# A change to a kernel

A Trainium2 kernel in raw Bass. Each change is traced through the code before it is run; then its result is given, and at the end why.

## The inputs

From the reference program:

~~~python
D_MODEL = 1024
BATCH = 1
SEQ = 256
DEPTH = 2
DEC_BATCH = 8
DEC_SEQ = 4
PAST_LEN = 256
PAGE_SIZE = 128
N_HEADS = 8
HEAD_DIM = D_MODEL // N_HEADS
IDX_HEADS = 8
IDX_DIM = 64
IDX_TOPK = 256
IDX_QBLOCK = 64
ATTN_SCALE = HEAD_DIM ** -0.5
ATTN_SPLITS = (N_HEADS * HEAD_DIM,
               2 * N_HEADS * HEAD_DIM,
               3 * N_HEADS * HEAD_DIM,
               3 * N_HEADS * HEAD_DIM + IDX_HEADS * IDX_DIM,
               3 * N_HEADS * HEAD_DIM + IDX_HEADS * IDX_DIM + IDX_DIM)
ATTN_IN = 3 * N_HEADS * HEAD_DIM + IDX_HEADS * IDX_DIM + IDX_DIM + IDX_HEADS
GM_CHUNK = 128
GM_WIDTH = D_MODEL
GM_GROUPS = 8
GM_GROUP_DIM = GM_WIDTH // GM_GROUPS
D_FF = 2816
N_EXPERTS = 8
TOP_K_EXPERTS = 2
D_FF_EXPERT = 3584
N_ATTN_LAYERS = (DEPTH + 1) // 2
N_GMLP_LAYERS = DEPTH // 2
EPS = 1e-6
NEG = -1e30
kernel_name = 'dsa_gmlp_hybrid_step'
~~~

The reference program's inputs, by name, type and shape:

~~~text
x_prompt: float32 [1, 256, 1024]
x_sample: float32 [8, 4, 1024]
cache_k: float32 [1, 20, 128, 8, 128]
cache_v: float32 [1, 20, 128, 8, 128]
cache_kidx: float32 [1, 20, 128, 64]
page_table: int32 [8, 2]
norm_mix: float32 [2, 1024]
norm_ffn: float32 [2, 1024]
attn_w_in: float32 [1, 1024, 3656]
attn_g_q: float32 [1, 128]
attn_g_k: float32 [1, 128]
attn_g_kidx: float32 [1, 64]
attn_w_out: float32 [1, 1024, 1024]
gm_w_in: float32 [1, 1024, 2048]
gm_ln_g: float32 [1, 1024]
gm_ln_b: float32 [1, 1024]
gm_w_s: float32 [1, 8, 128, 128]
gm_b_s: float32 [1, 8, 128]
gm_w_out: float32 [1, 1024, 1024]
ffn_w_gate: float32 [1, 1024, 2816]
ffn_w_up: float32 [1, 1024, 2816]
ffn_w_down: float32 [1, 2816, 1024]
moe_w_router: float32 [1, 1024, 8]
moe_w_gate: float32 [1, 8, 1024, 3584]
moe_w_up: float32 [1, 8, 1024, 3584]
moe_w_down: float32 [1, 8, 3584, 1024]
~~~

## The kernel

This version passes the check below. Parts that the changes do not touch are left out, as marked.

~~~python
# ... lines 1 to 3 stand in the diff
from concourse.alu_op_type import AluOpType as ALU
F32 = mybir.dt.float32
F32R = mybir.dt.float32r
I32 = mybir.dt.int32
ACT = mybir.ActivationFunctionType
AX = mybir.AxisListType
P = 128
D = 1024
KD = D // P
NP = 256
NSEQ, TS = 8, 4
NS = NSEQ * TS
T = NP + NS
ROWS = [P, P, NS]
H, HD = 8, 128
IH, ID = 8, 64
PAST = 256
PAGES = PAST // P
WS = PAST + TS
# ... lines 23 to 25 left out
E = 8
CH = 512
NCH = DFE // CH
SLOT = KD * CH
RING = 7
EPS = 1e-6
NEG = -1e30
MARK = -3e38
MARKED = -2e38
# ... lines 35 to 39 left out
WRING = 4
# ... lines 41 to 53 left out
class Bank:
# ... lines 55 to 57 left out
    def add(self, name, consumer):
        self.index[name] = len(self.order)
        self.order.append(consumer)
    def ap(self, name):
        return self.banks[self.index[name] % len(self.banks)]
    def full(self, name):
        return self.full_sem, self.index[name] + 1
    def freed(self, name):
        n = self.index[name]
        who = self.order[n]
        return self.freed_sem[who], self.order[:n + 1].count(who)
    def free_sem(self, name):
        return self.freed_sem[self.order[self.index[name]]]
    def room(self, engine, name):
        n = self.index[name] - len(self.banks)
        if n >= 0:
            who = self.order[n]
            engine.wait_ge(self.freed_sem[who], self.order[:n + 1].count(who))
def build(nc, a, out):
    ctx = ExitStack()
    def sem(name):
        return ctx.enter_context(nc.semaphore(name))
    def sb(name, shape, dt=F32, stack=None):
        return (stack or ctx).enter_context(nc.sbuf_tensor(name, shape, dt))
    def both(name, shape, stack=None):
# ... lines 83 to 89 stand in the diff
    iota = sb("iota", [P, P])
    epst = sb("epst", [P, 1])
    trunk = ExitStack()
    xT = sb("xT", [P, KD, T], stack=trunk)
    hT, hT_r = both("hT", [P, KD, T], trunk)
    bmask = sb("bmask", [NS, NSEQ], stack=trunk)
    rep4 = sb("rep4", [TS, NS], stack=trunk)
    gT = sb("gT", [P, 35], stack=trunk)
    rt = sb("rt", [P, T], stack=trunk)
    early = ExitStack()
    under = ExitStack()
    hE, hE_r = both("hE", [P, KD, T], under)
    under.close()
    tok = sb("tok", [P, 3, D], stack=early)
    vmask3 = sb("vmask3", [NS, TS, NSEQ], stack=early)
    vmask = sb("vmask", [NS, TS], stack=early)
    selm = sb("selm", [P, 2, NS], stack=early)
    rep32 = sb("rep32", [NS, P], stack=early)
    rep8 = sb("rep8", [IH, P], stack=early)
    small = sb("small", [35, P], stack=early)
    wi = sb("wi", [P, 2, IH], stack=early)
    wiT = sb("wiT", [IH, NS], stack=early)
    selw = sb("selw", [P, 2, NS], stack=early)
    kiT = sb("kiT", [P, T], stack=early)
    kitok = sb("kitok", [P, 3, ID], stack=early)
    sc0 = sb("sc0", [P, P], stack=early)
    sc1 = sb("sc1", [P, NP], stack=early)
    scs = sb("scs", [NS, WS], stack=early)
    m8 = sb("m8", [P, 8], stack=early)
    madd_s = sb("madd_s", [NS, PAST + NS], stack=early)
    madd_t = sb("madd_t", [NS, TS], stack=early)
    maddr = sb("maddr", [P, PAST + NS], stack=early)
# ... lines 122 to 140 stand in the diff
    rt2 = sb("rt2", [P, 2, T], stack=early)
    qkv = ExitStack()
    wde = sb("wde", [P, WRING, 1024], F32R, stack=qkv)
    qkv.close()
# ... lines 145 to 148 left out
    pt_i = sb("pt_i", [1, NSEQ * PAGES], I32, stack=early)
# ... lines 150 to 205 left out
    a_full, a_act, a_dve = sem("a_full"), sem("a_act"), sem("a_dve")
    b_full, b_act, b_dve = sem("b_full"), sem("b_act"), sem("b_dve")
    A = Bank(banks[0:6], a_full, {"act": a_act, "dve": a_dve})
    B = Bank(banks[6:8], b_full, {"act": b_act, "dve": b_dve})
    w_in = [sem(f"w_in{i}") for i in range(RING)]
    x_in = [sem(f"x_in{i}") for i in range(3)]
    par_in, pt_in, kip_in, gm_in, wr_in, ws_in = (sem(n) for n in
# ... lines 213 to 219 stand in the diff
    kt_free, part_used = sem("kt_free"), sem("part_used")
    stored = sem("stored")
    ln_ok, lnroot, ws_ok, wsS_ok = (sem(n) for n in ("ln_ok", "lnroot", "ws_ok", "wsS_ok"))
    mk_ok, mix_ok, ln_bad = (sem(n) for n in ("mk_ok", "mix_ok", "ln_bad"))
    moe_zero, neg_m1, ex_ok, sel_ok, items_ok = (sem(n) for n in ("moe_zero", "neg_m1", "ex_ok", "sel_ok", "items_ok"))
    d_head, d_tail, p_tail, d_used = (sem(n) for n in ("d_head", "d_tail", "p_tail", "d_used"))
    h_head, h_tail, hh_head, hh_tail = (sem(n) for n in ("h_head", "h_tail", "hh_head", "hh_tail"))
    q_head, q_tail, q_used = sem("q_head"), sem("q_tail"), sem("q_used")
    t_full, pg_full, ga_full, sc_full = (sem(n) for n in ("t_full", "pg_full", "ga_full", "sc_full"))
    heTh_ok, xgh_ok, hoh_ok, yh_ok = (sem(n) for n in ("heTh_ok", "xgh_ok", "hoh_ok", "yh_ok"))
    sg_ok, he_ok, heT_ok, xg_ok, pickT_ok, y_ok, pick_ok, sc_ok = (sem(n) for n in
        ("sg_ok", "he_ok", "heT_ok", "xg_ok", "pickT_ok", "y_ok", "pick_ok", "sc_ok"))
    NU = 6
    unit_tile = [0, 0, 1, 1, 1, 1]
# ... lines 234 to 259 stand in the diff
            A.add(("v", m, half), "act")
    for m in range(3):
        for half in range(2):
            A.add(("kt", m, half), "act")
    B.add("st", "act")
    B.add("stn", "act")
    NPG = NSEQ * PAGES
# ... lines 267 to 336 left out
        last = min(4 * i + 3, NFB - 1)
# ... lines 338 to 352 left out
    def w3(name, n=CH, k=KD, ring=ring):
        return ring[slot[name]][:, 0:k * n].rearrange("p (k f) -> p k f", k=k)
# ... lines 355 to 370 left out
    VQ0 = first_of["v", 0]
    FD0, GV0, GU0, GO0 = (first_of[t] for t in (("fd", 0, 0), ("gv", 0), ("gu", 0), ("go", 0)))
    def in_tile(n, ring=ring):
# ... lines 374 to 377 left out
        return w3(tile, width, ring=ring)[:, :, P * q:P * q + P]
# ... lines 379 to 390 left out
    def half_of(g, h, ring=ring):
# ... lines 392 to 406 left out
    x_prompt, x_sample = a["x_prompt"][0], a["x_sample"].rearrange("b t d -> (b t) d")
    n_pool = a["cache_k"].shape[1]
# ... lines 409 to 415 left out
    o_ki = (out["kidx_prompt"][0].rearrange("n s d -> (n s) d"),
# ... lines 417 to 419 left out
    def rows_of(pair, m):
        return pair[0][P * m:P * m + P, :] if m < 2 else pair[1]
    block = ctx.enter_context(nc.Block())
    @block.sync
    def _(sp):
# ... lines 425 to 439 stand in the diff
            elif name == "kiwi":
                t = tile_cols(s, SMALLW)
                sp.dma_start(t[:, :, 0:ID], cols(w_att, KI0, ID)).then_inc(got, 16)
                sp.dma_start(t[:, :, ID:2 * ID], cols(w_att, KI0, ID)).then_inc(got, 16)
                sp.dma_start(t[:, :, 2 * ID:SMALLW], cols(w_att, WI0, IH)).then_inc(got, 16)
            elif name[0] in ("q", "k", "v"):
# ... lines 446 to 454 stand in the diff
                    sp.dma_start(ring[s][:, D * j:D * j + D], src).then_inc(got, 16)
            elif name[0] == "wo":
                sp.dma_start(tile_cols(s, CH), cols(w_o, CH * name[1], CH)).then_inc(got, 16)
            elif name[0] in ("fg", "fu"):
                w = w_fg if name[0] == "fg" else w_fu
                width = min(CH, DFF - CH * name[1])
                sp.dma_start(tile_cols(s, width), cols(w, CH * name[1], width)).then_inc(got, 16)
            elif name[0] == "fd":
                _, half, part = name
                k = min(8, NFB - 8 * part)
                src = w_fd[1024 * part:1024 * part + P * k, CH * half:CH * half + CH]
                sp.dma_start(ring[s][:, 0:k * CH].rearrange("p (k f) -> p k f", k=k),
                             src.rearrange("(k p) f -> p k f", p=P)).then_inc(got, 16)
            elif name[0] in ("gv", "gu"):
                c0 = (D if name[0] == "gv" else 0) + CH * name[1]
                sp.dma_start(tile_cols(s, CH), cols(w_gi, c0, CH)).then_inc(got, 16)
            elif name[0] == "go":
                sp.dma_start(tile_cols(s, CH), cols(w_go, CH * name[1], CH)).then_inc(got, 16)
        def expert_tile(e, g, kind, c):
            s, got = expert_slot(g), w_in[expert_slot(g)]
            if kind != DOWN:
                w = a["moe_w_gate" if kind == GATE else "moe_w_up"][0]
                src = w[bass.ds(e, 1), :, CH * c:CH * c + CH].rearrange("o (k p) f -> p (o k) f", p=P)
                sp.dma_start(tile_cols(s, CH), src).then_inc(got, 16)
# ... lines 479 to 483 left out
        for g, (kind, c) in enumerate(PRO + BODY):
            if g < RING:
                sp.wait_ge(*stream[N0 + g - RING][1])
            else:
                sp.wait_ge(q_used, U0 + 2 * (g - RING + 1))
            expert_tile(c // NCH, g, kind, c % NCH)
        sp.wait_ge(items_ok, 1)
# ... lines 491 to 500 left out
    def _(pool):
        done = [0]
        def link(ins):
            done[0] += 1
            ins.then_inc(pchain, 1)
            pool.wait_ge(pchain, done[0])
# ... lines 507 to 514 left out
        select(ident[:], ALU.not_equal, 1.0, 0, [[-1, P]], 1).then_inc(const, 1)
# ... lines 516 to 522 left out
        for g in range(2):
            select(selm4[:, g, :, :].rearrange("p (b t) h -> p b t h", t=TS), ALU.not_equal, 1.0, P * g,
                   [[-NS, NSEQ], [-1, TS], [-TS, IH]], 1)
        select(rep32[:].rearrange("k (j q) -> k j q", j=4), ALU.not_equal, 1.0, 0, [[0, 4], [-1, NS]], 1)
        select(rep4[:].rearrange("k (b t) -> k b t", t=TS), ALU.not_equal, 1.0, 0, [[0, NSEQ], [-1, TS]], 1)
        select(upper[:], ALU.is_ge, 0.0, -1, [[1, P]], -1)
        select(bmask[:], ALU.is_ge, 0.0, 0, [[-TS, NSEQ]], 1)
        link(select(vmask3[:], ALU.is_ge, 0.0, 0, [[-1, TS], [-TS, NSEQ]], 1))
        select(bmask[:], ALU.is_ge, 0.0, TS - 1, [[TS, NSEQ]], -1)
        select(vmask3[:], ALU.is_ge, 0.0, TS - 1, [[0, TS], [TS, NSEQ]], -1)
# ... lines 533 to 556 stand in the diff
        select(sc1[:], ALU.is_ge, NEG, P, [[-1, NP]], 1).then_inc(masked, 1)
        pool.wait_ge(*A.freed(("wst", 1)))
        select(wsT[:], ALU.is_ge, 0.0, 0, [[0, 8], [1, P]], -1).then_inc(ws_ok, 1)
        pool.wait_ge(*A.freed(("go", KD - 1)))
# ... lines 561 to 564 left out
    def _(act):
        nonlocal N_STORED
        done = [0]
        def link(ins):
            done[0] += 1
            ins.then_inc(achain, 1)
            act.wait_ge(achain, done[0])
        def copy(dst, src):
            return nc.scalar.activation(dst, src, ACT.Copy)
        def store(dst, src):
            nonlocal N_STORED
            N_STORED += 1
            act.dma_start(dst, src).then_inc(stored, 16)
        split = [0]
        def heads_before(stop):
            while split[0] < stop:
                n = split[0]
                act.wait_ge(*arrived_at[quarters[n][0]])
                ahead, first = (WRING, 0) if n < F0 else (WD, F0)
                if n >= first + ahead:
                    act.wait_ge(d_used, n - ahead + 1)
                copy(its_heads(n), in_tile(n)).then_inc(d_head, 1)
                split[0] += 1
        def h_heads(ready, seen, src=hL):
            for c in range(KD):
# ... lines 590 to 621 stand in the diff
                h, r = 2 * p + j, slice(ID * j, ID * j + ID)
# ... lines 623 to 654 stand in the diff
                if n >= 2:
                    act.wait_ge(*B.full(("qkn", n - 2)))
                nc.scalar.activation(sq2[:, n % 2, :], A.ap(("qk", n))[:, 0:T], ACT.Square).then_inc(qsq, 1)
                heads_before(n + 1 + WRING)
            if n >= 1:
                j = n - 1
                act.wait_ge(*B.full(("qkn", j)))
                if j >= 2:
# ... lines 663 to 668 stand in the diff
            for m in range(3):
                r = ROWS[m]
                copy(tok[0:r, m, CH * half:CH * half + CH], A.ap(("v", m, half))[0:r, :]).then_inc(a_act, 1)
        act.wait_ge(*A.freed(("v", 2, 1)))
        for m in range(3):
            store(rows_of(o_v, m), tok[0:ROWS[m], m, :])
        for m in range(3):
            for half in range(2):
                act.wait_ge(*A.full(("kt", m, half)))
                r = ROWS[m]
                copy(ktok[0:r, m, CH * half:CH * half + CH], A.ap(("kt", m, half))[0:r, :]).then_inc(a_act, 1)
# ... lines 680 to 689 left out
        def take_kt(n):
# ... lines 691 to 693 left out
            copy(KT[:, n % 2, 0:4, :], A.ap(("ktr", n, 0))[:].rearrange("p (h s) -> p h s", h=4)).then_inc(a_act, 1)
        take_kt(0)
        for b in range(NSEQ):
# ... lines 697 to 699 left out
            if 1 <= b <= NU:
# ... lines 701 to 704 left out
                copy(PT[:, u % 2, :], A.ap(("pt", u))[:]).then_inc(a_act, 1)
# ... lines 706 to 783 left out
        for m in range(3):
            act.wait_ge(neg_m1, m + 1)
            nc.scalar.activation(ex[0:ROWS[m], m, :], lg[0:ROWS[m], m, 0:E], ACT.Exp,
                                 bias=cden[0:ROWS[m], m, 0:1]).then_inc(ex_ok, 1)
# ... lines 788 to 853 left out
    def _(dve):
        v = nc.vector
        done = [0]
        def link(ins):
            done[0] += 1
            ins.then_inc(chain, 1)
            dve.wait_ge(chain, done[0])
# ... lines 861 to 868 left out
        def h_tail_of(c):
            turned[0] += 1
            dve.wait_ge(h_head, turned[0])
            v.tensor_tensor(hL_r[:, c, :], hL[:, c, :], hT_r[:, c, :].bitcast(F32), ALU.subtract).then_inc(h_tail, 1)
        def norm(n, xt_ready, dst=None):
            if xt_ready:
                dve.wait_ge(*xt_ready)
            v.tensor_tensor(hT[:, 4:8, :], xT[:, 4:8, :], xT[:, 4:8, :], ALU.mult).then_inc(sq_dve, 1)
            dve.wait_ge(*B.freed(("ssq", n)))
            link(v.reciprocal(rt[:], rt[:]))
            for c in range(KD):
                v.scalar_tensor_tensor(out=(hT if dst is None else dst)[:, c, :], in0=xT[:, c, :],
                                       scalar=gT[:, 8 * n + c:8 * n + c + 1],
                                       in1=rt[:], op0=ALU.mult, op1=ALU.mult).then_inc(h_ready, 1)
                if dst is hL and c >= 1:
                    h_tail_of(c - 1)
            if dst is hL:
                h_tail_of(KD - 1)
# ... lines 887 to 900 stand in the diff
                h, r = 2 * p + j, slice(ID * j, ID * j + ID)
# ... lines 902 to 943 stand in the diff
                link(v.max(m8[0:NS, :], scs[:]))
                if last:
                    link(v.memset(m8[0:NS, 1:8], MARK))
                link(v.match_replace(scs[:], m8[0:NS, :], scs[:], MARK))
                yield
            dve.wait_ge(masked, 1)
            for scx in (sc0, sc1):
                for r in range(TOPK_P // 8):
                    link(v.max(m8[:], scx[:]))
                    link(v.match_replace(scx[:], m8[:], scx[:], MARK))
                    yield
            v.tensor_scalar(sc0[:], sc0[:], MARKED, NEG, ALU.is_gt, ALU.mult).then_inc(smask_ok, 1)
            v.tensor_scalar(sc1[:], sc1[:], MARKED, NEG, ALU.is_gt, ALU.mult).then_inc(smask_ok, 1)
            link(v.tensor_scalar(scs[:], scs[:], MARKED, NEG, ALU.is_gt, ALU.mult))
            link(v.tensor_tensor(scs[:, PAST:WS], scs[:, PAST:WS], madd_t[:], ALU.min))
            v.tensor_copy(madd_s[:, 0:PAST], scs[:, 0:PAST])
            link(v.tensor_scalar(scs[:, PAST:WS], scs[:, PAST:WS], NEG, None, ALU.subtract))
            own = madd_s[:, PAST:PAST + NS].rearrange("p (b t) -> p b t", t=TS)
            link(v.tensor_tensor(own, scs[:, PAST:WS].unsqueeze(1).broadcast_to([NS, NSEQ, TS]),
# ... lines 963 to 978 stand in the diff
                next(choosing, None)
        for _ in choosing:
            pass
        def softmax_in(u, rows, nh, w, bank, mask):
            half = sm[0:rows, u % 2, 0:nh * w].rearrange("p (h w) -> p h w", h=nh)
            if u >= 2:
                dve.wait_ge(*A.full(("pt", u - 2) if u - 2 < NU else ("spt", u - 2 - NU)))
            v.tensor_tensor(half, bank[0:rows, 0:nh * w].rearrange("p (h w) -> p h w", h=nh),
                            mask.unsqueeze(1).broadcast_to([rows, nh, w]), ALU.add).then_inc(a_dve, 1)
# ... lines 988 to 993 left out
        def softmax_out(u, rows, nh, w, half):
            dve.wait_ge(exp_ok, u + 1)
            link(v.reciprocal(st[0:rows, 2 * (u % 2) + 1, 4:4 + nh], st[0:rows, 2 * (u % 2) + 1, 0:nh]))
            v.tensor_tensor(half, half, st[0:rows, 2 * (u % 2) + 1, 4:4 + nh].unsqueeze(2).broadcast_to([rows, nh, w]),
                            ALU.mult).then_inc(p_ok, 1)
        def take_kt(n):
# ... lines 1000 to 1002 left out
            v.tensor_copy(KT[:, n % 2, 4:8, :], A.ap(("ktr", n, 1))[:].rearrange("p (h s) -> p h s", h=4))\
             .then_inc(a_dve, 1)
# ... lines 1005 to 1056 left out
        for m in range(3):
# ... lines 1058 to 1064 left out
            ins = v.bn_aggr(mv[0:r, m, 0:2], bn[0:r, m, :])
# ... lines 1066 to 1107 left out
        v.tensor_copy(lg[:, 0:2, 0:E], A.ap("rt")[:, 0:2 * E].rearrange("p (m e) -> p m e", m=2))
        v.tensor_copy(lg[0:NS, 2, 0:E], A.ap("rt")[0:NS, 2 * E:3 * E]).then_inc(a_dve, 1)
        dve.wait_ge(*A.freed("rt"))
        for m in range(3):
# ... lines 1112 to 1116 left out
            ins = v.tensor_scalar(sel[0:r, m, :], wk[0:r, m, 0:E], MARKED, None, ALU.is_lt)
# ... lines 1118 to 1218 left out
    def _(pe):
        mm = nc.tensor.matmul
        tr = nc.tensor.transpose
        def weights(name):
            pe.wait_ge(*arrived_at[name])
        def ssq(n):
            B.room(pe, ("ssq", n))
            pe.wait_ge(sq_act, n + 1)
            pe.wait_ge(sq_dve, n + 1)
            for c in range(KD):
                last = mm(B.ap(("ssq", n))[:, 0:T], ones[:], hT[:, c, :], start=(c == 0), stop=(c == KD - 1))
            last.then_inc(b_full, 1)
        def project(group, tile, col, ready, rhs=hT, k=KD, width=P, ncols=T):
            A.room(pe, group)
            for c in range(k):
                if ready is not None:
                    pe.wait_ge(ready[0], ready[1] + c)
                last = mm(A.ap(group)[0:width, 0:ncols], tile[:, c, col:col + width], rhs[:, c, 0:ncols],
                          start=(c == 0), stop=(c == k - 1))
            last.then_inc(a_full, 1)
# ... lines 1239 to 1244 left out
        def project_split(group, n, tails, ready=None):
# ... lines 1246 to 1248 left out
            for c in range(KD):
                if ready is not None:
                    pe.wait_ge(h_tail, ready + c)
# ... lines 1252 to 1254 left out
            last.then_inc(a_full, 1)
        def to_tokens(group, src, m, half, ready):
# ... lines 1257 to 1261 left out
            last.then_inc(a_full, 1)
        def project_tokens_split(name, half, n0, tails, seen=None):
            for m in range(3):
                A.room(pe, (name, m, half))
            for q in range(QU):
                pe.wait_ge(*its_tails_ready(n0 + q))
                if seen is not None:
                    pe.wait_ge(h_tail, seen + 2 * q + 2)
                w_h, w_l = its_heads(n0 + q), in_tile(n0 + q, ring_r)
                for m in range(3):
# ... lines 1272 to 1277 left out
                    if q == QU - 1:
                        last.then_inc(a_full, 1)
                read.then_inc(d_used, 1)
        start_counters(pe, q_used)
        pe.wait_ge(const, 1)
        pe.wait_ge(par_in, 16 * 8)
        tr(A.ap("par")[:, 0:35], small[:], ident[0:35, 0:35]).then_inc(a_full, 1)
        for m in range(3):
            pe.wait_ge(x_in[m], 16)
        for c in range(KD):
# ... lines 1288 to 1299 stand in the diff
        A.room(pe, "wi")
        for m in range(2):
            for c in range(KD):
                mm(A.ap("wi")[:, IH * m:IH * m + IH], hE[:, c, P * m:P * m + P], kw[:, c, 2 * ID:SMALLW],
                   start=(c == 0), stop=(c == KD - 1))
        for c in range(KD):
            last = mm(A.ap("wi")[0:IH, 64:64 + NS], kw[:, c, 2 * ID:SMALLW], hE[:, c, NP:T],
# ... lines 1307 to 1318 stand in the diff
            for j in range(4):
# ... lines 1320 to 1358 stand in the diff
            mm(B.ap(("qkn", n))[:, 0:T], ones[:], sq2[:, n % 2, :], start=True, stop=True).then_inc(b_full, 1)
        for n in range(16):
# ... lines 1361 to 1366 stand in the diff
        for m in range(3):
            for half in range(2):
                to_tokens(("kt", m, half), kT, m, half, A.freed(("qk", 15)))
        def keys_turn(n):
            weights(("kp", n // 4))
            page = ring[slot[("kp", n // 4)]][:, D * (n % 4):D * (n % 4) + D]
            for q in range(2):
# ... lines 1374 to 1377 left out
                last.then_inc(a_full, 1)
        def keys_dot(n):
            b, pg = n // 2, n % 2
# ... lines 1381 to 1386 left out
            if n == NPG - 1:
                last.then_inc(b_full, 1)
# ... lines 1389 to 1393 left out
        for b in range(NSEQ):
            if b < NU:
# ... lines 1396 to 1400 left out
                last.then_inc(a_full, 1)
# ... lines 1402 to 1661 left out
def kernel(**inputs):
# ... lines 1663 to 1666 left out
    arrays, ins, outs = {}, {}, {}
    for name in INS:
        x = np.ascontiguousarray(inputs[name])
        arrays[f"in_{name}"] = x
        ins[name] = nc.dram_tensor(f"in_{name}", x.shape, mybir.dt.from_np(x.dtype), kind="ExternalInput").ap()
    for name, shape in OUTS.items():
        outs[name] = nc.dram_tensor(f"out_{name}", shape, F32, kind="ExternalOutput").ap()
# ... lines 1674 to 1677 left out
~~~

## The check

Each version is built for the chip and then run in the instruction-level simulator with its race detector on. The run must end, and the outputs must be finite and agree with the reference within bounds. A version can fail by a data race, a semaphore race, a deadlock, NaN or inf, wrong values, a read of memory that it has not written, or a refusal by the build. The simulator fills memory that was never written with NaN and refuses most reads of bytes that still belong to an earlier tile.

## Change 1, to the kernel above

~~~diff
--- before.py
+++ after.py
@@ -1,3 +1,4 @@
+import itertools
 from contextlib import ExitStack
 import concourse.bass as bass
 from concourse import mybir
@@ -83,7 +84,19 @@
         with ExitStack() as under:
             bits12 = sb(name + "_r", shape, F32R, stack=under)
         return sb(name, shape, stack=stack), bits12
-    ring, ring_r = zip(*(both(f"ring{i}", [P, SLOT]) for i in range(RING)))
+    rings = [both(f"ring{i}", [P, SLOT]) for i in range(RING - 2)]
+    idx = ExitStack()
+    qiz = sb("qiz", [P, IH, T], stack=idx)
+    qix = sb("qix", [P, NSEQ, IH, TS], stack=idx)
+    kipT = sb("kipT", [P, NSEQ * PAGES, P], stack=idx)
+    kip = sb("kip", [P, NSEQ * PAGES, 2, ID], stack=idx)
+    kisq = sb("kisq", [P, T], stack=idx)
+    rls = sb("rls", [P, 2, WS], stack=idx)
+    selm4 = sb("selm4", [P, 2, NS, IH], stack=idx)
+    idx.close()
+    assert IH * T + NSEQ * NS + 2 * NSEQ * PAGES * P + T + 2 * WS + 2 * NS * IH <= 2 * SLOT
+    rings += [both(f"ring{i}", [P, SLOT]) for i in range(RING - 2, RING)]
+    ring, ring_r = zip(*rings)
     ident = sb("ident", [P, P])
     ones = sb("ones", [P, P])
     upper = sb("upper", [P, P])
@@ -122,19 +135,12 @@
     big = sb("big", [P, 6 * CH], stack=early)
     rl = big[:].rearrange("p (g c) -> p g c", g=6)
     ktok = big[:].rearrange("p (m c) -> p m c", m=3)
+    kieps = big[:, KD * T:KD * T + T]
+    xin = ktok
+    hN = big[:, 0:KD * T].rearrange("p (k t) -> p k t", k=KD)
     stS = big[:, 0:CH]
     stN = big[0:NS, CH:CH + H * NS]
     sPT = big[:, 2 * CH:2 * CH + 6 * P].rearrange("p (g c) -> p g c", g=2)
-    idx = ExitStack()
-    qiz = sb("qiz", [P, IH, T], stack=idx)
-    qix = sb("qix", [P, NSEQ, IH, TS], stack=idx)
-    kip = sb("kip", [P, NSEQ * PAGES, 2, ID], stack=idx)
-    kipT = sb("kipT", [P, NSEQ * PAGES, P], stack=idx)
-    kip0 = sb("kip0", [P, NSEQ * PAGES, ID], stack=idx)
-    kisq = sb("kisq", [P, T], stack=idx)
-    rls = sb("rls", [P, 2, WS], stack=idx)
-    selm4 = sb("selm4", [P, 2, NS, IH], stack=idx)
-    idx.close()
     qT = sb("qT", [P, H, T], stack=early)
     kT = sb("kT", [P, H, T], stack=early)
     sq2 = sb("sq2", [P, 2, T], stack=early)
@@ -213,7 +219,8 @@
         ("par_in", "pt_in", "kip_in", "gm_in", "wr_in", "ws_in"))
     const, zeros, chain, achain, pchain = (sem(n) for n in ("const", "zeros", "chain", "achain", "pchain"))
     sq_act, sq_dve, root, h_ready = (sem(n) for n in ("sq_act", "sq_dve", "root", "h_ready"))
-    par_ok, kisq_ok, kiroot, kiT_ok, kip2_ok = (sem(n) for n in ("par_ok", "kisq_ok", "kiroot", "kiT_ok", "kip2_ok"))
+    par_ok, kisq_ok, kiroot, kiT_ok, kip2_ok, kieps_ok = (sem(n) for n in ("par_ok", "kisq_ok", "kiroot", "kiT_ok", "kip2_ok", "kieps_ok"))
+    hg_ready = sem("hg_ready")
     score_ok, masked, smask_ok, selw_ok = (sem(n) for n in ("score_ok", "masked", "smask_ok", "selw_ok"))
     qsq, qroot, qk_ok = (sem(n) for n in ("qsq", "qroot", "qk_ok"))
     neg_ok, exp_ok, p_ok = (sem(n) for n in ("neg_ok", "exp_ok", "p_ok"))
@@ -234,26 +241,29 @@
     unit_heads = [range(0, 4), range(4, 8), range(0, 2), range(2, 4), range(4, 6), range(6, 8)]
     A.add("par", "dve")
     for c in range(KD):
-        A.add(("xt", c), "act" if c % 2 == 0 else "dve")
+        A.add(("xt", c), "dve")
     B.add(("ssq", 0), "act")
     for p in range(4):
         A.add(("qi", p), "act" if p % 2 == 0 else "dve")
     A.add("ki", "dve")
     A.add("wi", "dve")
     B.add("kissq", "act")
-    A.add("wrep", "dve")
     for q in range(4):
         A.add(("kipt", q), "act")
-    A.add("kio", "act")
-    for g in range(2):
-        A.add(("iss", g), "act")
-    A.add("isel", "dve")
-    for g in range(6):
-        A.add(("is", g), "act")
     for n in range(16):
         A.add(("qk", n), "dve")
         if n:
             B.add(("qkn", n - 1), "act")
+        if n == 0:
+            A.add("wrep", "dve")
+            A.add("kio", "act")
+            for g in range(2):
+                A.add(("iss", g), "act")
+        elif n < 4:
+            if n == 1:
+                A.add("isel", "dve")
+            for g in range(2 * n - 2, 2 * n):
+                A.add(("is", g), "act")
     B.add(("qkn", 15), "act")
     for half in range(2):
         for m in range(3):
@@ -425,15 +435,22 @@
         sp.dma_start(pt_i[0:1, :], a["page_table"].rearrange("(o b) n -> o (b n)", o=1)).then_inc(pt_in, 16)
         for m in range(1, 3):
             src = x_prompt[P * m:P * m + P, :] if m < 2 else x_sample
-            sp.dma_start(tok[0:ROWS[m], m, :], src).then_inc(x_in[m], 16)
-        pages = None
+            sp.dma_start(xin[0:ROWS[m], m, :], src).then_inc(x_in[m], 16)
         for n, (name, _) in enumerate(stream):
             if n >= RING:
                 sp.wait_ge(*stream[n - RING][1])
             if n == 1:
                 sp.wait_ge(par_in, 16 * 8)
             if n == 3:
-                sp.wait_ge(kip_in, 16 * NSEQ * PAGES)
+                sp.wait_ge(pt_in, 16)
+                for j in range(NSEQ * PAGES):
+                    pg = sp.value_load(pt_i[0:1, j:j + 1], min_val=0, max_val=n_pool - 1)
+                    sp.dma_start(kip[:, j, 0, :], a["cache_kidx"][0][bass.ds(pg, 1), :, :].rearrange("o s d -> (o s) d"))\
+                      .then_inc(kip_in, 16)
+            if n == RING - 2:
+                sp.wait_ge(*A.full(("is", 5)))
+                sp.wait_ge(*A.freed("wrep"))
+                sp.wait_ge(*A.freed("isel"))
             s, got = n % RING, w_in[n % RING]
             if name == "qi":
                 sp.dma_start(tile_cols(s, CH), cols(w_att, QI0, CH)).then_inc(got, 16)
@@ -446,9 +463,6 @@
                 c0 = {"q": Q0, "k": K0, "v": V0}[name[0]] + CH * name[1]
                 sp.dma_start(tile_cols(s, CH), cols(w_att, c0, CH)).then_inc(got, 16)
             elif name[0] in ("kp", "vp"):
-                if pages is None:
-                    sp.wait_ge(pt_in, 16)
-                    pages = True
                 for j in range(2 * PAGES):
                     pg = sp.value_load(pt_i[0:1, 4 * name[1] + j:4 * name[1] + j + 1], min_val=0, max_val=n_pool - 1)
                     src = cache[name[0]][bass.ds(pg, 1), :, :].rearrange("o s c -> (o s) c")
@@ -533,24 +547,17 @@
         nc.gpsimd.iota(iota[:], [[1, P]], base=0, channel_multiplier=0,
                        allow_small_or_imprecise_dtypes=True).then_inc(const, 1)
         pool.wait_ge(kip_in, 16 * NSEQ * PAGES)
-        for j in range(2):
-            last = nc.gpsimd.tensor_copy(kip[:, :, j, :], kip0[:, :, :])
-        last.then_inc(kip2_ok, 1)
+        nc.gpsimd.tensor_copy(kip[:, :, 1, :], kip[:, :, 0, :]).then_inc(kip2_ok, 1)
         def tail_of(n):
             pool.wait_ge(d_head, n + 1)
             nc.gpsimd.tensor_tensor(in_tile(n, ring_r), in_tile(n), its_heads(n).bitcast(F32), ALU.subtract)\
               .then_inc(p_tail, 1)
-        pool.wait_ge(*A.full("wi"))
-        for c in range(KD):
-            pool.wait_ge(h_head, c + 1)
-            nc.gpsimd.tensor_tensor(hE_r[:, c, :], hE[:, c, :], hT_r[:, c, :].bitcast(F32), ALU.subtract)\
-              .then_inc(h_tail, 1)
-        for n in range(7):
+        for n in range(13):
             tail_of(n)
         pool.wait_ge(score_ok, 2)
         select(sc0[:], ALU.is_ge, NEG, 0, [[-1, P]], 1)
         select(sc1[:], ALU.is_ge, NEG, P, [[-1, NP]], 1).then_inc(masked, 1)
-        for n in range(7, VQ0):
+        for n in range(13, VQ0):
             tail_of(n)
         pool.wait_ge(smask_ok, 2)
         select(sc0[:], ALU.is_ge, NEG, 0, [[-1, P]], 1)
@@ -590,32 +597,25 @@
                 act.wait_ge(ready, seen + c + 1)
                 copy(hT_r[:, c, :], src[:, c, :]).then_inc(h_head, 1)
         start_counters(act, pickT_ok)
-        act.dma_start(tok[:, 0, :], x_prompt[0:P, :]).then_inc(x_in[0], 16)
+        act.dma_start(xin[:, 0, :], x_prompt[0:P, :]).then_inc(x_in[0], 16)
         for r, w in enumerate((a["norm_mix"][0], a["norm_ffn"][0], a["norm_mix"][1], a["norm_ffn"][1])):
             act.dma_start(small[8 * r:8 * r + 8, :], w.rearrange("(c p) -> c p", p=P)).then_inc(par_in, 16)
         act.dma_start(small[32:33, :], a["attn_g_q"]).then_inc(par_in, 16)
         act.dma_start(small[33:34, :], a["attn_g_k"]).then_inc(par_in, 16)
         act.dma_start(small[34:35, 0:ID], a["attn_g_kidx"]).then_inc(par_in, 16)
         act.dma_start(small[34:35, ID:P], a["attn_g_kidx"]).then_inc(par_in, 16)
-        act.wait_ge(pt_in, 16)
-        for j in range(NSEQ * PAGES):
-            pg = act.value_load(pt_i[0:1, j:j + 1], min_val=0, max_val=n_pool - 1)
-            act.dma_start(kip0[:, j, :], a["cache_kidx"][0][bass.ds(pg, 1), :, :].rearrange("o s d -> (o s) d"))\
-               .then_inc(kip_in, 16)
         def squares_and_root(n, xt_ready):
             act.wait_ge(*xt_ready)
             nc.scalar.activation(hT[:, 0:4, :], xT[:, 0:4, :], ACT.Square).then_inc(sq_act, 1)
             act.wait_ge(*B.full(("ssq", n)))
             nc.scalar.activation(rt[:], B.ap(("ssq", n))[:, 0:T], ACT.Sqrt, bias=epst[:, 0:1], scale=1.0 / D)\
               .then_inc(b_act, 1)
-        for c in range(0, KD, 2):
-            act.wait_ge(*A.full(("xt", c)))
-            copy(xT[:, c, :], A.ap(("xt", c))[:, 0:T]).then_inc(a_act, 1)
-        act.wait_ge(const, 1)
-        act.wait_ge(*A.freed(("xt", KD - 2)))
-        squares_and_root(0, A.freed(("xt", KD - 1)))
+        act.wait_ge(*A.freed(("xt", 3)))
+        nc.scalar.activation(hT[:, 0:4, :], xT[:, 0:4, :], ACT.Square)
+        act.wait_ge(*A.freed(("xt", KD - 1)))
+        nc.scalar.activation(hT[:, 4:8, :], xT[:, 4:8, :], ACT.Square).then_inc(sq_act, 1)
         act.wait_ge(zeros, 1)
-        for p in (0, 2):
+        def take_qi(p):
             act.wait_ge(*A.full(("qi", p)))
             bank = A.ap(("qi", p))
             for j in range(2):
@@ -623,32 +623,37 @@
                 copy(qiz[r, h, :], bank[r, 0:T])
                 last = copy(qix[r, :, h, :], bank[r, NP:T].rearrange("p (b t) -> p b t", t=TS))
             last.then_inc(a_act, 1)
+        take_qi(0)
+        act.wait_ge(*B.full(("ssq", 0)))
+        nc.scalar.activation(rt[:], B.ap(("ssq", 0))[:, 0:T], ACT.Sqrt, bias=epst[:, 0:1], scale=1.0 / D)\
+          .then_inc(b_act, 1)
+        take_qi(2)
+        act.wait_ge(sq_dve, 1)
+        h_heads(h_ready, 0, hN)
+        heads_before(2)
         act.wait_ge(*A.full("ki"))
         nc.scalar.activation(kisq[:], A.ap("ki")[:, 0:T], ACT.Square).then_inc(kisq_ok, 1)
         act.wait_ge(*B.full("kissq"))
-        act.wait_ge(h_ready, KD)
-        nc.scalar.activation(rt[:], B.ap("kissq")[:, 0:T], ACT.Sqrt, bias=epst[:, 0:1], scale=1.0 / P)\
-          .then_inc(b_act, 1)
+        nc.scalar.activation(rt[:], B.ap("kissq")[:, 0:T], ACT.Sqrt, scale=1.0 / P).then_inc(b_act, 1)
+        heads_before(3)
         for q in range(4):
             act.wait_ge(*A.full(("kipt", q)))
             copy(kipT[:, 4 * q:4 * q + 4, :], A.ap(("kipt", q))[:].rearrange("p (a s) -> p a s", a=4)).then_inc(a_act, 1)
-        act.wait_ge(*A.full("kio"))
-        kio = A.ap("kio")[:, 0:3 * P].rearrange("p (m d) -> p m d", m=3)
-        copy(kitok[:, 0:2, :], kio[:, 0:2, 0:ID])
-        copy(kitok[0:NS, 2, :], kio[0:NS, 2, 0:ID]).then_inc(a_act, 1)
-        act.wait_ge(*A.freed("kio"))
-        for m in range(3):
-            store(rows_of(o_ki, m), kitok[0:ROWS[m], m, :])
-        for g in range(2):
-            act.wait_ge(*A.full(("iss", g)))
-            nc.scalar.activation(rls[:, g, :], A.ap(("iss", g))[:, 0:WS], ACT.Relu, scale=ID ** -0.5).then_inc(a_act, 1)
-        h_heads(h_ready, 0, hE)
-        act.wait_ge(*A.full("isel"))
-        for g in range(6):
-            if g < WRING:
-                heads_before(g + 1)
-            act.wait_ge(*A.full(("is", g)))
-            nc.scalar.activation(rl[:, g, :], A.ap(("is", g))[:], ACT.Relu, scale=ID ** -0.5).then_inc(a_act, 1)
+        def take_indexer(n):
+            if n == 0:
+                act.wait_ge(*A.full("kio"))
+                kio = A.ap("kio")[:, 0:3 * P].rearrange("p (m d) -> p m d", m=3)
+                copy(kitok[:, 0:2, :], kio[:, 0:2, 0:ID])
+                copy(kitok[0:NS, 2, :], kio[0:NS, 2, 0:ID]).then_inc(a_act, 1)
+                for g in range(2):
+                    act.wait_ge(*A.full(("iss", g)))
+                    nc.scalar.activation(rls[:, g, :], A.ap(("iss", g))[:, 0:WS], ACT.Relu, scale=ID ** -0.5)\
+                      .then_inc(a_act, 1)
+            else:
+                act.wait_ge(h_tail, KD)
+                for g in range(2 * n - 2, 2 * n):
+                    act.wait_ge(*A.full(("is", g)))
+                    nc.scalar.activation(rl[:, g, :], A.ap(("is", g))[:], ACT.Relu, scale=ID ** -0.5).then_inc(a_act, 1)
         for n in range(17):
             if n < 16:
                 act.wait_ge(*A.full(("qk", n)))
@@ -663,6 +668,12 @@
                     act.wait_ge(*A.freed(("qk", j - 2)))
                 nc.scalar.activation(rt2[:, j % 2, :], B.ap(("qkn", j))[:, 0:T], ACT.Sqrt, bias=epst[:, 0:1],
                                      scale=1.0 / HD).then_inc(b_act, 1)
+            if n < 4:
+                take_indexer(n)
+            if n == 4:
+                act.wait_ge(*A.freed("kio"))
+                for m in range(3):
+                    store(rows_of(o_ki, m), kitok[0:ROWS[m], m, :])
         heads_before(F0)
         act.wait_ge(*A.full(("v", 2, 1)))
         for half in range(2):
@@ -887,14 +898,22 @@
         start_counters(dve, sc_ok, y_ok)
         dve.wait_ge(*A.full("par"))
         v.tensor_copy(gT[:], A.ap("par")[:, 0:35]).then_inc(a_dve, 1)
-        for c in range(1, KD, 2):
+        for c in range(KD):
             dve.wait_ge(*A.full(("xt", c)))
+            if c == 0:
+                dve.wait_ge(*A.freed("par"))
+            v.tensor_scalar(hE[:, c, :], A.ap(("xt", c))[:, 0:T], gT[:, c:c + 1], None, ALU.mult).then_inc(hg_ready, 1)
             v.tensor_copy(xT[:, c, :], A.ap(("xt", c))[:, 0:T]).then_inc(a_dve, 1)
-        dve.wait_ge(*A.freed(("xt", KD - 1)))
-        dve.wait_ge(*A.full(("xt", KD - 1)))
-        norm(0, A.freed(("xt", KD - 2)), hE)
+        dve.wait_ge(const, 2)
+        link(v.tensor_reduce(selm[:], selm4[:], AX.X, ALU.add))
+        link(v.tensor_reduce(vmask[:], vmask3[:], AX.X, ALU.add))
+        link(v.tensor_scalar(madd_t[:], vmask[:], 1.0, -NEG, ALU.subtract, ALU.mult))
+        dve.wait_ge(sq_act, 1)
+        link(v.tensor_tensor(hT[:, 0:4, :], hT[:, 0:4, :], hT[:, 4:8, :], ALU.add))
+        link(v.tensor_tensor(hT[:, 0:2, :], hT[:, 0:2, :], hT[:, 2:4, :], ALU.add))
+        v.tensor_tensor(hT[:, 0, :], hT[:, 0, :], hT[:, 1, :], ALU.add).then_inc(sq_dve, 1)
         dve.wait_ge(zeros, 1)
-        for p in (1, 3):
+        def take_qi(p):
             dve.wait_ge(*A.full(("qi", p)))
             bank = A.ap(("qi", p))
             for j in range(2):
@@ -902,42 +921,58 @@
                 v.tensor_copy(qiz[r, h, :], bank[r, 0:T])
                 last = v.tensor_copy(qix[r, :, h, :], bank[r, NP:T].rearrange("p (b t) -> p b t", t=TS))
             last.then_inc(a_dve, 1)
+        take_qi(1)
+        dve.wait_ge(*B.freed(("ssq", 0)))
+        v.scalar_tensor_tensor(out=kieps[:], in0=rt[:], scalar=EPS * P, in1=rt[:], op0=ALU.mult, op1=ALU.mult)\
+         .then_inc(kieps_ok, 1)
+        dve.wait_ge(kieps_ok, 1)
+        link(v.reciprocal(rt[:], rt[:]))
+        for c in range(KD):
+            v.tensor_tensor(hN[:, c, :], hE[:, c, :], rt[:], ALU.mult).then_inc(h_ready, 1)
+        take_qi(3)
         dve.wait_ge(*B.freed("kissq"))
         link(v.reciprocal(rt[:], rt[:]))
         v.scalar_tensor_tensor(out=kiT[:], in0=A.ap("ki")[:, 0:T], scalar=gT[:, 34:35], in1=rt[:],
                                op0=ALU.mult, op1=ALU.mult).then_inc(a_dve, 1)
         dve.wait_ge(*A.full("wi"))
+        for c in range(KD):
+            dve.wait_ge(h_head, c + 1)
+            v.tensor_tensor(hE_r[:, c, :], hN[:, c, :], hT_r[:, c, :].bitcast(F32), ALU.subtract).then_inc(h_tail, 1)
         v.tensor_scalar(wi[:], A.ap("wi")[:, 0:2 * IH].rearrange("p (m h) -> p m h", m=2), IH ** -0.5, None, ALU.mult)
         v.tensor_scalar(wiT[:], A.ap("wi")[0:IH, 64:64 + NS], IH ** -0.5, None, ALU.mult).then_inc(a_dve, 1)
-        dve.wait_ge(const, 2)
-        link(v.tensor_reduce(selm[:], selm4[:], AX.X, ALU.add))
-        link(v.tensor_reduce(vmask[:], vmask3[:], AX.X, ALU.add))
-        dve.wait_ge(*A.full("wrep"))
-        v.tensor_tensor(selw[:, 0, :], selm[:, 0, :], A.ap("wrep")[:, 0:NS], ALU.mult)
-        v.tensor_tensor(selw[:, 1, :], selm[:, 1, :], A.ap("wrep")[:, 0:NS], ALU.mult).then_inc(a_dve, 1)
-        dve.wait_ge(*A.full("isel"))
-        v.tensor_copy(scs[:], A.ap("isel")[0:NS, 0:WS]).then_inc(a_dve, 1)
-        dve.wait_ge(*A.freed("isel"))
-        link(v.tensor_tensor(scs[:, PAST:WS], scs[:, PAST:WS], vmask[:], ALU.mult))
-        link(v.tensor_scalar(madd_t[:], vmask[:], 1.0, -NEG, ALU.subtract, ALU.mult))
-        link(v.tensor_tensor(scs[:, PAST:WS], scs[:, PAST:WS], madd_t[:], ALU.add))
-        for i, scx in ((0, sc0), (1, sc1)):
-            w = P * (i + 1)
-            per = CH // w
-            for h in range(IH):
-                g, j = (h // per, h % per) if i == 0 else (2 + h // per, h % per)
-                if j == 0:
-                    dve.wait_ge(*A.freed(("is", g)))
-                src = rl[:, g, w * j:w * j + w]
-                if h == 0:
-                    ins = v.tensor_scalar(scx[:], src, wi[:, i, h:h + 1], None, ALU.mult)
-                else:
-                    ins = v.scalar_tensor_tensor(out=scx[:], in0=src, scalar=wi[:, i, h:h + 1], in1=scx[:],
-                                                 op0=ALU.mult, op1=ALU.add)
-                if h == IH - 1:
-                    ins.then_inc(score_ok, 1)
-                else:
-                    link(ins)
+        dve.wait_ge(*A.freed("wi"))
+        def take_indexer(n):
+            if n == 0:
+                dve.wait_ge(*A.full("wrep"))
+                v.tensor_tensor(selw[:, 0, :], selm[:, 0, :], A.ap("wrep")[:, 0:NS], ALU.mult)
+                v.tensor_tensor(selw[:, 1, :], selm[:, 1, :], A.ap("wrep")[:, 0:NS], ALU.mult).then_inc(a_dve, 1)
+            elif n == 1:
+                dve.wait_ge(*A.full("isel"))
+                v.tensor_copy(scs[:], A.ap("isel")[0:NS, 0:WS]).then_inc(a_dve, 1)
+                dve.wait_ge(*A.freed("isel"))
+                link(v.tensor_tensor(scs[:, PAST:WS], scs[:, PAST:WS], vmask[:], ALU.mult))
+                link(v.tensor_tensor(scs[:, PAST:WS], scs[:, PAST:WS], madd_t[:], ALU.add))
+        def scores():
+            for i, scx in ((0, sc0), (1, sc1)):
+                w = P * (i + 1)
+                per = CH // w
+                for h in range(IH):
+                    g, j = (h // per, h % per) if i == 0 else (2 + h // per, h % per)
+                    if j == 0:
+                        dve.wait_ge(*A.freed(("is", g)))
+                    src = rl[:, g, w * j:w * j + w]
+                    if h == 0:
+                        ins = v.tensor_scalar(scx[:], src, wi[:, i, h:h + 1], None, ALU.mult)
+                    else:
+                        ins = v.scalar_tensor_tensor(out=scx[:], in0=src, scalar=wi[:, i, h:h + 1], in1=scx[:],
+                                                     op0=ALU.mult, op1=ALU.add)
+                    if h == IH - 1:
+                        ins.then_inc(score_ok, 1)
+                        dve.wait_ge(score_ok, i + 1)
+                    else:
+                        link(ins)
+                    if h % 2:
+                        yield
         def rounds():
             for r in range(TOPK_S // 8 + 1):
                 last = r == TOPK_S // 8
@@ -963,16 +998,20 @@
                                  bmask[:].unsqueeze(2).broadcast_to([NS, NSEQ, TS]), ALU.mult))
             v.tensor_scalar(madd_s[:, PAST:PAST + NS], madd_s[:, PAST:PAST + NS], NEG, None, ALU.add).then_inc(mk_ok, 1)
             yield
-        choosing = rounds()
+        choosing = itertools.chain(scores(), rounds())
+        take_indexer(0)
         for n in range(16):
             dve.wait_ge(*B.freed(("qkn", n)))
             link(v.reciprocal(rt2[:, n % 2, :], rt2[:, n % 2, :]))
             dst, g = (qT, 32) if n < 8 else (kT, 33)
             v.scalar_tensor_tensor(out=dst[:, n % 8, :], in0=A.ap(("qk", n))[:, 0:T], scalar=gT[:, g:g + 1],
                                    in1=rt2[:, n % 2, :], op0=ALU.mult, op1=ALU.mult).then_inc(a_dve, 1)
+            if n == 0:
+                take_indexer(1)
             if n + WRING >= VQ0:
                 tails_before(n + 1 + WRING)
-            next(choosing, None)
+            if n >= 3:
+                next(choosing, None)
         for n in range(VQ0 + WRING, F0):
             tails_before(n + 1)
             for _ in range(3):
@@ -1288,12 +1327,15 @@
             A.room(pe, ("xt", c))
             for m in range(3):
                 r = ROWS[m]
-                last = tr(A.ap(("xt", c))[:, P * m:P * m + r], tok[0:r, m, P * c:P * c + P], ident[0:r, 0:r])
+                last = tr(A.ap(("xt", c))[:, P * m:P * m + r], xin[0:r, m, P * c:P * c + P], ident[0:r, 0:r])
             last.then_inc(a_full, 1)
-        ssq(0)
         weights("qi")
         for p in range(4):
-            project(("qi", p), w3("qi"), P * p, (h_ready, 1) if p == 0 else None, hE)
+            project(("qi", p), w3("qi"), P * p, (hg_ready, 1) if p == 0 else None, hE)
+            if p == 1:
+                B.room(pe, ("ssq", 0))
+                pe.wait_ge(sq_dve, 1)
+                mm(B.ap(("ssq", 0))[:, 0:T], ones[:], hT[:, 0, :], start=True, stop=True).then_inc(b_full, 1)
         weights("kiwi")
         kw = w3("kiwi", SMALLW)
         project("ki", kw, 0, None, hE)
@@ -1307,12 +1349,10 @@
                       start=(c == 0), stop=(c == KD - 1))
         last.then_inc(a_full, 1)
         B.room(pe, "kissq")
+        pe.wait_ge(kieps_ok, 1)
+        mm(B.ap("kissq")[:, 0:T], ident[:], kieps[:], start=True, stop=False)
         pe.wait_ge(kisq_ok, 1)
-        mm(B.ap("kissq")[:, 0:T], ones[:], kisq[:], start=True, stop=True).then_inc(b_full, 1)
-        A.room(pe, "wrep")
-        pe.wait_ge(*A.freed("wi"))
-        pe.wait_ge(const, 2)
-        mm(A.ap("wrep")[:, 0:NS], rep8[:], wiT[:], start=True, stop=True).then_inc(a_full, 1)
+        mm(B.ap("kissq")[:, 0:T], ones[:], kisq[:], start=False, stop=True).then_inc(b_full, 1)
         pe.wait_ge(kip2_ok, 1)
         for q in range(4):
             A.room(pe, ("kipt", q))
@@ -1320,39 +1360,48 @@
                 last = tr(A.ap(("kipt", q))[:, P * j:P * j + P],
                           kip[:, 4 * q + j, :, :].rearrange("p a d -> p (a d)"), ident[:])
             last.then_inc(a_full, 1)
-        A.room(pe, "kio")
-        pe.wait_ge(*A.freed("ki"))
-        for m in range(3):
-            last = tr(A.ap("kio")[0:ROWS[m], P * m:P * m + P], kiT[:, P * m:P * m + ROWS[m]], ident[:])
-        last.then_inc(a_full, 1)
-        pe.wait_ge(*A.freed(("qi", 2)))
-        pe.wait_ge(*A.freed(("qi", 3)))
-        for g in range(2):
-            A.room(pe, ("iss", g))
-            for j in range(4):
-                b = 4 * g + j
-                rows = A.ap(("iss", g))[NS * j:NS * j + NS, :]
-                q = qix[:, b, :, :].rearrange("p h t -> p (h t)")
-                pe.wait_ge(*A.freed(("kipt", b // 2)))
-                mm(rows[:, 0:PAST], q, kipT[:, 2 * b:2 * b + 2, :].rearrange("p a s -> p (a s)"), start=True, stop=True)
-                last = mm(rows[:, PAST:WS], q, kiT[:, NP + TS * b:NP + TS * b + TS], start=True, stop=True)
-            last.then_inc(a_full, 1)
-        A.room(pe, "isel")
-        pe.wait_ge(*A.freed("wrep"))
-        for g in range(2):
-            pe.wait_ge(*A.freed(("iss", g)))
-            last = mm(A.ap("isel")[0:NS, 0:WS], selw[:, g, :], rls[:, g, :], start=(g == 0), stop=(g == 1))
-        last.then_inc(a_full, 1)
-        for g in range(6):
-            A.room(pe, ("is", g))
-            i = 0 if g < 2 else 1
-            w = P * (i + 1)
-            per = CH // w
-            for j in range(per):
-                h = (g if i == 0 else g - 2) * per + j
-                last = mm(A.ap(("is", g))[:, w * j:w * j + w], qiz[:, h, P * i:P * i + P], kiT[:, 0:w],
-                          start=True, stop=True)
-            last.then_inc(a_full, 1)
+        def indexer(n):
+            if n == 0:
+                A.room(pe, "wrep")
+                pe.wait_ge(*A.freed("wi"))
+                pe.wait_ge(const, 2)
+                mm(A.ap("wrep")[:, 0:NS], rep8[:], wiT[:], start=True, stop=True).then_inc(a_full, 1)
+                A.room(pe, "kio")
+                pe.wait_ge(*A.freed("ki"))
+                for m in range(3):
+                    last = tr(A.ap("kio")[0:ROWS[m], P * m:P * m + P], kiT[:, P * m:P * m + ROWS[m]], ident[:])
+                last.then_inc(a_full, 1)
+                pe.wait_ge(*A.freed(("qi", 2)))
+                pe.wait_ge(*A.freed(("qi", 3)))
+                for g in range(2):
+                    A.room(pe, ("iss", g))
+                    for j in range(4):
+                        b = 4 * g + j
+                        rows = A.ap(("iss", g))[NS * j:NS * j + NS, :]
+                        q = qix[:, b, :, :].rearrange("p h t -> p (h t)")
+                        pe.wait_ge(*A.freed(("kipt", b // 2)))
+                        mm(rows[:, 0:PAST], q, kipT[:, 2 * b:2 * b + 2, :].rearrange("p a s -> p (a s)"),
+                           start=True, stop=True)
+                        last = mm(rows[:, PAST:WS], q, kiT[:, NP + TS * b:NP + TS * b + TS], start=True, stop=True)
+                    last.then_inc(a_full, 1)
+                return
+            if n == 1:
+                A.room(pe, "isel")
+                pe.wait_ge(*A.freed("wrep"))
+                for g in range(2):
+                    pe.wait_ge(*A.freed(("iss", g)))
+                    last = mm(A.ap("isel")[0:NS, 0:WS], selw[:, g, :], rls[:, g, :], start=(g == 0), stop=(g == 1))
+                last.then_inc(a_full, 1)
+            for g in range(2 * n - 2, 2 * n):
+                A.room(pe, ("is", g))
+                i = 0 if g < 2 else 1
+                w = P * (i + 1)
+                per = CH // w
+                for j in range(per):
+                    h = (g if i == 0 else g - 2) * per + j
+                    last = mm(A.ap(("is", g))[:, w * j:w * j + w], qiz[:, h, P * i:P * i + P], kiT[:, 0:w],
+                              start=True, stop=True)
+                last.then_inc(a_full, 1)
         def head_ssq(n):
             B.room(pe, ("qkn", n))
             pe.wait_ge(qsq, n + 1)
@@ -1361,6 +1410,8 @@
             project_split(("qk", n), n, hE_r, 1 if n == 0 else None)
             if n:
                 head_ssq(n - 1)
+            if n < 4:
+                indexer(n)
         head_ssq(15)
         for half in range(2):
             project_tokens_split("v", half, VQ0 + QU * half, hE_r)
~~~

### Trace

**Step 1. The hunks in order.**
- Import of `itertools`.
- The idx buffers (qiz, qix, kipT, kip, kisq, rls, selm4) move under ring slots 5 and 6. `kip0` goes.
- `kieps`, `xin` and `hN` become views of `big`. The old idx block under qT/kT goes.
- New semaphores `kieps_ok` and `hg_ready`.
- Bank A order: all xt go to "dve"; wrep, kio, iss, isel and is move in between the qk groups.
- SP: x goes into `xin`; the cache_kidx loads are at n == 3; a gate is added at n == 5.
- Pool: one kip copy; the h tails are removed; `tail_of` is split at 13.
- ACT: squares, `take_qi`, `h_heads` from hN, `take_indexer` inside the qk loop.
- DVE: hE = xT·g, tree sum, kieps, hN, h tails, `take_indexer`, `scores` as a generator.
- PE: transposes from xin, one ssq matmul, kissq in two matmuls, `indexer(n)` after each early qk.

**Step 2. Space under the rings.** Floats per partition: qiz 8·288 = 2304, qix 256, kipT 2048, kip 2048, kisq 288, rls 520, selm4 512, in all 7976. Two slots hold 2·4096 = 8192, so the assert holds and the buffers lie in slots 5 and 6. The old block was 7976 + 1024 floats with later early buffers laid over it; early does not grow.

**Step 3. Does a ring load hit live idx bytes?** SP at n == 5 waits for `A.full(("is", 5))`, `A.freed("wrep")` and `A.freed("isel")`. PE reads qiz, qix, kipT, kip, kisq and rls no later than is 5, and matmuls complete in order. The DVE reads of selm4 are linked before the wrep consumption. The gate covers the readers, provided it can be met at all.

**Step 4. Views of big.** xin spans 0:3072, hN 0:2304, kieps 2304:2592. DVE waits `A.full(("xt", c))` for all eight c before it writes kieps or hN, so the transposes have finished reading xin. rl is written by ACT after `act.wait_ge(h_tail, KD)`, which follows the last hN read; kieps was read before `B.full("kissq")`, on which ACT had waited. hE shares bytes with tok, but tok is not written until `A.full(("v", 2, 1))`. No overlap survives.

**Step 5. New norm path.** ACT squares xT into hT in two halves with one sq_act increment; DVE adds 4, 2, then 1 planes, linked, with one sq_dve increment, so `ssq(n)` still sees n + 1 later. PE waits `sq_dve, 1` and sums hT[:, 0]. rt is sqrt(mean + eps); kieps = EPS·P·rt² goes through `ident` with start=True, then ones·kisq accumulates with start=False in the same bank and columns. Divided by P this gives mean + EPS·rt², the eps term rescaled for the unnormalised ki. qi and wi carry only a positive factor per token, which leaves each row's choice alone. ACT overwrites rt for kissq only after eight h_ready, which follow every DVE read of it. hE_r is written after `A.full("wi")`, when PE has read hE. These values hold.

**Step 6. Counts of a_dve up to the qk loop.** `freed` returns `self.order[:n + 1].count(who)`. In bank A the "dve" entries are par (1), xt 0..7 (9), qi 1 (10), qi 3 (11), ki (12), wi (13). DVE increments: gT copy 1, eight xT copies 9, take_qi(1) 10, take_qi(3) 11, kiT 12, wiT 13. `dve.wait_ge(*A.freed("wi"))` asks 13 and is met.

**Step 7. The order after wi.** The adds give: qk 0 (dve, 14), wrep (dve, 15), kio, iss 0, iss 1, qk 1 (dve, 16), isel (dve, 17), is 0, is 1, qk 2 (dve, 18). Positions: qk 0 at 19, wrep 20, kio 21, iss 22 and 23, qk 1 24, isel 25.
DVE issues `take_indexer(0)` before the loop: selw raises a_dve to 14, the number the bank assigns to qk 0. Then trip n = 0 raises it to 15.
Can PE overwrite qk 0 too early? isel at 25 uses its bank (25 − 6 = 19), and `room` asks for 14, which selw alone meets. But the next line, `pe.wait_ge(*A.freed("wrep"))`, asks for 15, which takes both. That swap is harmless.

**Step 8. Does trip n = 0 get that far?** PE: qk 0, wrep, kio, iss 0 and 1, then qk 1 (room: kipt 3 freed by ACT), then `head_ssq(0)`. ACT trip 0 squares qk 0, takes kio and iss; trip 1 reaches `B.full(("qkn", 0))` and takes the root. Its `heads_before` waits need d_used 1 and 2, which qk 0 and qk 1 presumably give (the inside of `project_split` is not printed). DVE then gets `B.freed(("qkn", 0))`, issues qk 0's product, a_dve = 15. PE goes on to isel with wrep at 15 and issues it. `A.full("isel")` is met.

**Step 9. The wait on isel.** Still in trip n = 0, `if n == 0: take_indexer(1)` runs:
`v.tensor_copy(scs[:], A.ap("isel")[0:NS, 0:WS]).then_inc(a_dve, 1)` raises a_dve to 16.
`dve.wait_ge(*A.freed("isel"))` asks for 17, because the order list counts qk 1 before isel.
The missing increment belongs to qk 1's `scalar_tensor_tensor`, issued by DVE in trip n = 1, behind this wait in the same stream. Does another engine raise a_dve? "dve" entries are consumed by DVE, and every printed a_dve increment is a Vector one; the printed ACT lines raise a_act. So DVE waits at 16 for 17 without end.

**Step 10. What stands still.** PE can do is 0 (needs 15), is 1, qk 2 and is 2; is 3 at position 30 needs qk 1's number 16, which the isel copy supplies. ACT stops in its j = 2 step at the latest on DVE-made counts: `A.freed(("qk", 0))` is met at 14, but j = 3 asks `A.freed(("qk", 1))` = 16, also met, and j = 4 asks for qk 2 = 18, never met. SP at n == 5 waits for isel = 17, also never met, so slots 5 and 6 are never loaded. Nothing frees DVE.

**Step 11. A possible earlier fault.** The early numbers let ACT pass `A.freed(("qk", 1))` at 16 before DVE has used rt2[:, 1] for qk 1. ACT at j = 3 would overwrite rt2[:, 1] unread. It needs B.full(("qkn", 3)), reached only if PE gets through qk 4: position 33 minus 6 is is 1, freed by ACT. So this unordered write might be reached while DVE hangs, but DVE's blocked read of qk 1 never issues, so the two accesses do not meet in a run that hangs.

**Step 12. Weighing.** The buffers, aliases and arithmetic hold. The bank list places qk 1 ahead of isel, while DVE consumes isel ahead of qk 1 and waits for its own later increment. This is met on every schedule, so the expected result is a hang in the first trip of DVE's qk loop.

Verdict before the run: it deadlocks (chance of passing: 3 in 100).

### Result

The version deadlocked.

~~~text
DeadlockException: Deadlock detected!
simulate(): machine quiescent with 13 timeline(s) still parked — deadlock:
  Core 0: DVE waits for an instruction of its own.
  The program has branches, so an instruction said to be still to come may never run.
  Core 0: DVE is stuck at I-2828 (TensorTensor, kernel.py:953): a_dve (Sem102) is 16 and must be >= 17. DVE I-2835 (TensorScalarPtr, kernel.py:1007) would add 1, but comes 4 instructions after this wait, on the same engine; 102 more instructions would add to it.
  Core 0: PL is stuck at I-1236 (TensorTensor, kernel.py:553): d_head (Sem163) is 7 and must be >= 8. ACT I-1385 (Activation, kernel.py:580) would add 1, but comes 3 instructions after I-1381, where ACT is stuck; 106 more instructio
~~~

## Trying a fix

Step 9 found this: DVE has raised a_dve to 16 and waits for 17, `A.freed("isel")`; the missing increment is qk 1's product, behind it. Step 7's early wrep swap is the same slip. DVE must consume in bank order; PE already issues in it, so DVE's calls should move.

~~~diff
--- before.py
+++ after.py
@@ -1000,5 +1000,4 @@
             yield
         choosing = itertools.chain(scores(), rounds())
-        take_indexer(0)
         for n in range(16):
             dve.wait_ge(*B.freed(("qkn", n)))
@@ -1007,6 +1006,6 @@
             v.scalar_tensor_tensor(out=dst[:, n % 8, :], in0=A.ap(("qk", n))[:, 0:T], scalar=gT[:, g:g + 1],
                                    in1=rt2[:, n % 2, :], op0=ALU.mult, op1=ALU.mult).then_inc(a_dve, 1)
-            if n == 0:
-                take_indexer(1)
+            if n < 2:
+                take_indexer(n)
             if n + WRING >= VQ0:
                 tails_before(n + 1 + WRING)
~~~

DVE now raises a_dve to 14 at qk 0, 15 at wrep, 16 at qk 1, 17 at isel and 18 at qk 2, as the bank counts. PE issues qk 1 and head_ssq(0) before it needs wrep freed, and qk 2 with head_ssq(1) before qk 3 needs isel, so no new cycle appears. Rt2's guard counts the right product again. The main risk is a race in the overlaid ring slots or in left-out lines that the hang hid. Chance of passing: 86 in 100.

The patched version passed the check.

The run confirms that the hang is gone and that nothing hid behind it in the check; the patched version was not run on a chip. The patch cures the fault: DVE's increments follow the bank list and no wait is added. It gives up reading wrep before qk 0's product and isel before qk 1's. Moving wrep was not tested alone, so its need is unproven. No other printed place needs mending.

## Why change 1 failed

`freed` returns `self.order[:n + 1].count(who)`, which names the right release only if that engine consumes its groups in the order in which they were added. Before the change wrep, isel and the is groups were all added and consumed ahead of qk 0, so the two orders agreed. A chip would hang too: the Trainium skill's PSUM page gives VectorE a strict FIFO queue, and its page on hangs names unsatisfiable semaphore waits as a cause.

The trace in hindsight. The verdict was right, and step 9 decided it.

Step 10 is false in "j = 3 asks `A.freed(("qk", 1))` = 16, also met, and j = 4 asks for qk 2": ACT reaches neither. PE stops at qk 3, position 31, whose bank was isel's (25), count 17; this takes `project_split` to ask for room as `project` does, in lines that are not printed. ACT is then likely held in trip 3 on `A.full(("qk", 3))`; `d_head` at 7 fits `heads_before(7)` in trip 2. The SP wait is also misnamed: the first wait of the gate is `A.full(("is", 5))`, which PE never gives, so SP does not reach the one for isel's 17.

Step 11 is false in "position 33 minus 6 is is 1": qk 4 is at 34, and 28 is qk 2, count 18. So the feared rt2 overwrite is out of reach; in the patched version the counts there match the products.

Step 8 presumed that `project_split` raises `d_used`. The seventh head needs `d_used` at 3, and it was made, so the run bears that out.

To carry over. When groups move in a bank list whose release numbers are counted per engine, write out that engine's increments in program order beside the list; a wait in that engine's own stream for a group's release number, placed before the consumption of a group listed earlier for the same engine, never ends if no other increment makes up the count.
